# A change to a kernel

A Trainium2 kernel in raw Bass. Each change is traced through the code before it is run; then its result is given, and at the end why.

## The inputs

From the reference program:

~~~python
D_MODEL = 1024
BATCH = 1
SEQ = 512
DEPTH = 1
HEAD_DIM = 64
N_ATTN_HEADS = 8
ATTN_WIDTH = N_ATTN_HEADS * HEAD_DIM
N_CONV_GROUPS = 8
CONV_WIDTH = D_MODEL - ATTN_WIDTH
CONV_K = 3
IN_WIDTH = 3 * ATTN_WIDTH + 3 * CONV_WIDTH
DILATED_BRANCHES = ((128, 1), (512, 4), (2048, 16))
MAX_HALF = max(w // 2 for w, _ in DILATED_BRANCHES)
Q_BLOCK = 128
N_EXPERTS = 32
TOP_K = 4
D_FF = D_MODEL
SWIGLU_ALPHA = 1.702
SWIGLU_LIMIT = 7.0
EXPERT_BLOCK = 256
RMS_EPS = 1e-5
NEG_INF = -1e30
kernel_name = "hybrid_dilated_attn_shortconv_moe_encoder"
_drawn_inputs = setup_inputs
def setup_inputs(seed: int = 0) -> dict:
    key = jax.random.key(seed)
    ks = jax.random.split(key, 16)
    f32 = jnp.float32
    def gain(k, n):
        return jnp.ones((DEPTH, n), f32) + 0.02 * jax.random.normal(k, (DEPTH, n), f32)
    return {
        "x": jax.random.normal(ks[0], (BATCH, SEQ, D_MODEL), f32),
        "mix_norm_g": gain(ks[1], D_MODEL),
        "w_in": jax.random.normal(ks[2], (DEPTH, D_MODEL, IN_WIDTH), f32) * D_MODEL ** -0.5,
        "conv_w": jax.random.normal(ks[3], (DEPTH, CONV_K, CONV_WIDTH), f32) * CONV_K ** -0.5,
        "attn_out_norm_g": gain(ks[4], ATTN_WIDTH),
        "conv_out_norm_g": gain(ks[5], CONV_WIDTH),
        "w_out": jax.random.normal(ks[6], (DEPTH, D_MODEL, D_MODEL), f32) * D_MODEL ** -0.5,
        "ffn_norm_g": gain(ks[7], D_MODEL),
        "w_router": jax.random.normal(ks[8], (DEPTH, D_MODEL, N_EXPERTS), f32) * D_MODEL ** -0.5,
        "b_router": 0.01 * jax.random.normal(ks[9], (DEPTH, N_EXPERTS), f32),
        "w_gate_up": jax.random.normal(ks[10], (DEPTH, N_EXPERTS, D_MODEL, 2 * D_FF), f32) * D_MODEL ** -0.5,
        "b_gate_up": 0.01 * jax.random.normal(ks[11], (DEPTH, N_EXPERTS, 2 * D_FF), f32),
        "w_down": jax.random.normal(ks[12], (DEPTH, N_EXPERTS, D_FF, D_MODEL), f32) * D_FF ** -0.5,
        "b_down": 0.01 * jax.random.normal(ks[13], (DEPTH, N_EXPERTS, D_MODEL), f32),
        "final_norm_g": jnp.ones((D_MODEL,), f32) + 0.02 * jax.random.normal(ks[14], (D_MODEL,), f32),
    }
def setup_inputs(seed=0):
    import zlib
    import numpy as np
    out = dict(_drawn_inputs(seed))
    spreads = {}
    factors = {'b_gate_up': 8.0, 'b_down': 8.0, 'final_norm_g': 2.873}
    for name, (base, spread) in spreads.items():
        noise = np.random.default_rng([zlib.crc32(name.encode()), seed]).standard_normal(out[name].shape)
        drawn = base * np.exp(spread * noise) if base else spread * noise
        out[name] = __import__('jax').numpy.asarray(drawn.astype(out[name].dtype))
    for name, factor in factors.items():
        out[name] = (out[name] * factor).astype(out[name].dtype)
    return out
~~~

## The kernel

This version passes the check below. Parts that the changes do not touch are left out, as marked.

~~~python
from contextlib import ExitStack
import math
import concourse.bass as bass
from concourse import mybir
P = 128
F32 = mybir.dt.float32
F32R = mybir.dt.float32r
I32 = mybir.dt.int32
U32 = mybir.dt.uint32
ALU = mybir.AluOpType
ACT = mybir.ActivationFunctionType
AX = mybir.AxisListType
SEQ, D_MODEL = 512, 1024
TT = SEQ // P
KD = D_MODEL // P
HEADS, HEAD_DIM = 8, 64
AW = HEADS * HEAD_DIM
CW = D_MODEL - AW
NA, NC_ = AW // P, CW // P
BRANCHES = ((128, 1), (512, 4), (2048, 16))
E, TOPK = 32, 4
D_FF = D_MODEL
EPS = 1e-5
LIMIT, ALPHA = 7.0, 1.702
CHUNK = 2048
RAW_FRONT, SPLIT_FRONT = 4, 2
RAW = 12
GU_CHUNKS = D_MODEL // P
DN_CHUNKS = D_FF // (2 * P)
JOB = GU_CHUNKS + DN_CHUNKS
IN_FLIGHT = 3
BODY = 1
TURNS = BODY * JOB // RAW
FIRST = 2
TILE = 96
GROUP = 32
GROUPS = TILE // GROUP
ENGINES = 16
RUN = TILE // ENGINES
QUARTER = D_MODEL // 4
COLS = P // GROUP
ROUNDS = -(-SEQ // TILE)
PLACES = (ROUNDS + 1) * E
ROWS = TILE * PLACES
NONE = 65535
MASKED = -1e30
def front_chunks():
    q, k, v, gb, gc, u = (AW // P * i for i in range(6))
    qk = [("qk", q + p, k + p) for p in range(NA)]
    conv = [("conv", gb, gc), ("conv", u, u + 1), ("conv", gb + 1, gc + 1),
            ("conv", u + 2, u + 3), ("conv", gb + 2, gc + 2), ("conv", gb + 3, gc + 3)]
    return [qk[0], ("v", v, v + 1), ("v", v + 2, v + 3), qk[1], conv[0], qk[2], conv[1], qk[3],
            conv[2], conv[3], conv[4], conv[5]]
CONV_TILES = [("gb", 0), ("gc", 0), ("u", 0), ("u", 1), ("gb", 1), ("gc", 1),
              ("u", 2), ("u", 3), ("gb", 2), ("gc", 2), ("gb", 3), ("gc", 3)]
CONV_DONE = [2, 5, 9, 11]
def build(nc, x, mix_norm_g, w_in, conv_w, attn_out_norm_g, conv_out_norm_g, w_out, ffn_norm_g,
          w_router, b_router, w_gate_up, b_gate_up, w_down, b_down, final_norm_g, out):
    chunks = front_chunks()
    N_IN = len(chunks)
    N_FRONT = N_IN + D_MODEL // (2 * P)
    tiles_of = [TT if c[0] == "v" else 2 for c in chunks]
    first_tile = [sum(tiles_of[:i]) for i in range(N_IN + 1)]
    xn_rows = nc.dram_tensor("xn_rows", (SEQ, D_MODEL), F32, kind="Internal").ap()
    lists = nc.dram_tensor("lists", (ROWS, 2), U32, kind="Internal").ap()
    sum_rows = nc.dram_tensor("sum_rows", (SEQ, D_MODEL), F32, kind="Internal").ap()
    ctx = ExitStack()
    def sb(name, shape, dt=F32):
        return ctx.enter_context(nc.sbuf_tensor(name, shape, dt))
    def sem(name):
        return ctx.enter_context(nc.semaphore(name))
    def overlay(offset, *tensors):
        with ExitStack() as c:
            if offset:
                c.enter_context(nc.sbuf_tensor(f"before_{tensors[0][0]}", [P, offset // 4], F32))
            got = [c.enter_context(nc.sbuf_tensor(n, s, d)) for n, s, d in tensors]
        return got if len(got) > 1 else got[0]
    with ctx:
        raw01 = sb("raw01", [P, RAW_FRONT, CHUNK])
        with ExitStack() as front_only:
            hi01 = front_only.enter_context(nc.sbuf_tensor("hi01", [P, SPLIT_FRONT, CHUNK], F32R))
            lo01 = front_only.enter_context(nc.sbuf_tensor("lo01", [P, SPLIT_FRONT, CHUNK], F32R))
        raw_g = sb("raw_g", [P, 2 * SPLIT_FRONT, CHUNK])
# ... lines 84 to 107 left out
        K, W = 1024, 896
        merged = overlay(0, ("merged", [P, KD, SEQ], F32))
        sq_x = overlay(0, ("sq_x", [P, D_MODEL], F32))
        xnT_hi, xnT_lo = overlay(16 * K, ("xnT_hi", [P, KD, SEQ], F32R), ("xnT_lo", [P, KD, SEQ], F32R))
        qk_hi, qk_lo = overlay(48 * K, ("qk_hi", [P, 2, 2, SEQ], F32R), ("qk_lo", [P, 2, 2, SEQ], F32R))
        v_sb = overlay(64 * K, ("v_sb", [P, TT, AW], F32))
        x_sb = overlay(64 * K, ("x_sb", [P, TT, D_MODEL], F32))
        probs, pT = overlay(80 * K, ("probs", [P, TT, SEQ], F32), ("pT", [P, 2, TT, SEQ], F32))
        diff, step4, step16, seen, seen_b, seen_c = overlay(
            80 * K, ("diff", [P, W], I32), ("step4", [P, W], I32), ("step16", [P, W], I32),
            ("seen", [P, W], F32), ("seen_b", [P, W], F32), ("seen_c", [P, W], F32))
        absd, log_m, bias_h, gb_sb, gc_sb, u_sb, z_sb, sq_sb, tap = overlay(
            104 * K, ("absd", [P, W], F32), ("log_m", [P, W], F32), ("bias_h", [P, 2, W], F32),
            ("gb_sb", [P, SEQ], F32), ("gc_sb", [P, SEQ], F32), ("u_sb", [P, 2, SEQ], F32),
            ("z_sb", [P, SEQ + 2], F32), ("sq_sb", [P, 2, SEQ], F32), ("tap", [P, SEQ], F32))
        mT_hi, mT_lo = overlay(16 * K, ("mT_hi", [P, KD, SEQ], F32R), ("mT_lo", [P, KD, SEQ], F32R))
        x1 = overlay(48 * K, ("x1", [P, TT, D_MODEL], F32))
        x1T = overlay(64 * K, ("x1T", [P, KD, SEQ], F32))
        xn = x1
        sq_x1 = overlay(126 * K, ("sq_x1", [P, D_MODEL], F32))
        pick_1, chosen_p = overlay(64 * K, ("pick_1", [P, TT, TILE], F32), ("chosen_p", [P, TT, TOPK, E], F32))
        pick, iota_n = overlay(28 * K, ("pick", [P, TT, TILE], F32), ("iota_n", [P, TILE], F32))
        empty = overlay(88 * K, ("empty", [P, ROWS // P * 2], U32))
        (logits, top_v, top_i, top_f, gexp, gsum, chosen, mask, rank, dest_f, dest, entry,
         iota_e, turn_f, part_i, part_f, before, cnt_f, token, token_1) = overlay(
            92 * K, ("logits", [P, TT, E], F32), ("top_v", [P, TT, 8], F32), ("top_i", [P, TT, 8], U32),
            ("top_f", [P, TT, TOPK], F32), ("gexp", [P, TT, TOPK], F32), ("gsum", [P, 2, TT], F32),
            ("chosen", [P, TT, TOPK, E], F32), ("mask", [P, TT, E], F32), ("rank", [P, TT, E], F32),
            ("dest_f", [P, TT * TOPK], F32), ("dest", [P, TT * TOPK], U32),
            ("entry", [P, TT * TOPK, 2], U32), ("iota_e", [P, E], F32), ("turn_f", [P, TT * TOPK], F32),
            ("part_i", [P, TT * TOPK], I32), ("part_f", [P, TT * TOPK], F32),
            ("before", [P, P], F32), ("cnt_f", [P, 4], F32),
            ("token", [P, TT], F32), ("token_1", [P, TT], F32))
        raw_b = overlay(32 * K, ("raw_b", [P, 2, CHUNK], F32))
        token_row, last_pick = overlay(0, ("token_row", [P, SEQ], F32), ("last_pick", [P, SEQ], F32))
        xT, aT, x_got = overlay(16 * K, ("xT", [P, KD, TILE], F32), ("aT", [P, KD, TILE], F32),
                                ("x_got", [P, D_MODEL], F32))
        gate_in, lin_in, sig_in = overlay(
            48 * K, ("gate_in", [P, GROUPS, QUARTER], F32), ("lin_in", [P, GROUPS, QUARTER], F32),
            ("sig_in", [P, GROUPS, QUARTER], F32))
        y_out, raw_c, raw_d = overlay(64 * K, ("y_out", [P, D_MODEL], F32), ("raw_c", [P, 2, CHUNK], F32),
                                      ("raw_d", [P, 1, CHUNK], F32))
        b_dn, b_row, b_gu, raw_a, raw_e = overlay(98 * K, ("b_dn", [P, 2 * D_FF], F32), ("b_row", [P, 2, QUARTER], F32),
                                     ("b_gu", [P, 2, QUARTER], F32), ("raw_a", [P, 2, CHUNK], F32),
                                     ("raw_e", [P, 1, CHUNK], F32))
        g_fin_row = overlay(92 * K, ("g_fin_row", [P, D_MODEL], F32))
        with ExitStack() as expert_banks:
            gu_bank = expert_banks.enter_context(nc.psum_tensor("gu_bank", [P, GROUPS, 512], F32))
        with ExitStack() as final_banks:
            fin_bank = final_banks.enter_context(nc.psum_tensor("fin_bank", [P, 8, 512], F32))
        bank = [ctx.enter_context(nc.psum_tensor(f"bank{i}", [P, 512], F32)) for i in range(8)]
# ... lines 159 to 161 left out
        g_mix_loaded = sem("g_mix_loaded")
        front_loaded = [sem(f"front_loaded{i}") for i in range(RAW_FRONT)]
        consts_made = sem("consts_made")
        bits_ready, bias_ready = sem("bits_ready"), sem("bias_ready")
# ... lines 166 to 184 left out
        mT_hi_ready, mT_lo_ready = sem("mT_hi_ready"), sem("mT_lo_ready")
# ... lines 186 to 201 left out
        b_gu_spread, b_dn_spread = sem("b_gu_spread"), sem("b_dn_spread")
        w_loaded = [sem(f"w_loaded{i}") for i in range(RAW)]
        w_used = sem("w_used")
        gather_list_loaded, x_gathered = sem("gather_list_loaded"), sem("x_gathered")
        x_got_cleared = sem("x_got_cleared")
        got_turned, xT_ready = sem("got_turned"), sem("xT_ready")
        gu_taken, gate_clamped, lin_clamped = sem("gu_taken"), sem("gate_clamped"), sem("lin_clamped")
        sig_ready, lin_gated, act_ready = sem("sig_ready"), sem("lin_gated"), sem("act_ready")
        aT_ready, b_row_cleared = sem("aT_ready"), sem("b_row_cleared")
        y_taken, y_ready = sem("y_taken"), sem("y_ready")
        scatter_list_loaded, y_stored = sem("scatter_list_loaded"), sem("y_stored")
        g_fin_loaded = sem("g_fin_loaded")
        token_row_made, last_list_taken = sem("token_row_made"), sem("last_list_taken")
        last_token_made, last_pick_made, fin_ready = sem("last_token_made"), sem("last_pick_made"), sem("fin_ready")
        sum_ready = sem("sum_ready")
        sum_loaded = [sem(f"sum_loaded{t}") for t in range(TT)]
        ss_f_ready, var_f_ready, std_f_ready = sem("ss_f_ready"), sem("var_f_ready"), sem("std_f_ready")
        rstd_f_ready, out_ready, out_stored = sem("rstd_f_ready"), sem("out_ready"), sem("out_stored")
        def raw_slot(m):
            for ring in (raw01, raw_a, raw_d, raw_b, raw_e, raw_c):
                if m < ring.shape[1]:
                    return ring[:, m, :]
                m -= ring.shape[1]
        def gu_chunk(n, i):
            return i if n == 0 else n * JOB - DN_CHUNKS + i
        def dn_chunk(n, i):
            return n * JOB + 2 * GU_CHUNKS + i
        def last_dn_chunk(i):
            return FIRST * JOB - DN_CHUNKS + i
        def later(first, b, step):
            return first if isinstance(b, int) and b == 0 else b * step + first
        assert BODY * JOB == TURNS * RAW
        def expert(j):
            return j % E if isinstance(j, int) else j & (E - 1)
        def round_(j):
            return j // E if isinstance(j, int) else j >> (E.bit_length() - 1)
        def fixed(eng, value):
            return value if isinstance(value, int) else eng.snap(eng.to_reg(value))
        def job_no(eng, n, b):
            return fixed(eng, later(n, b, BODY))
        def turns_of(eng, b):
            return [fixed(eng, later(16 * (turn + 1), b, 16 * TURNS)) for turn in range(TURNS + 2)]
        def is_split(i):
            return next(c[0] for n, c in enumerate(chunks) if i < first_tile[n + 1]) == "qk"
        def conv_tile(c):
            return [t for i in range(N_IN) if chunks[i][0] == "conv" for t in range(first_tile[i], first_tile[i + 1])][c]
        def splits_to(i):
            return sum(is_split(n) for n in range(i + 1))
        def front_loads(s):
            return 32 * (s // RAW_FRONT + (s % RAW_FRONT != 0))
        def first_half(ring, n):
            return ring[:, 0, :].rearrange("p (k two n) -> p k two n", k=KD, two=2)[:, :, n, :]
        def bodies(eng):
            eng.wait_ge(extra_ready, 1)
            extra = eng.value_load(extra_sb[0:1, 0:1], min_val=0, max_val=ROUNDS - 1)
            jobs = extra * E + (E - FIRST + BODY - 1)
            return eng.snap(jobs if BODY == 1 else (jobs * 171) >> 9)
        def wait_used(eng, s):
            if s < N_IN:
                eng.wait_ge(proj_ready, first_tile[s + 1])
            elif (s - N_IN) % 2 == 0:
                eng.wait_ge(mix_half_used, (s - N_IN) // 2 + 1)
            else:
                eng.wait_ge(mix_ready, 2 * TT * ((s - N_IN) // 2 + 1))
        block = ctx.enter_context(nc.Block())
        @block.sync
        def _(sp):
# ... lines 269 to 271 left out
            for s in range(N_FRONT):
                if s >= RAW_FRONT:
                    sp.wait_ge(front_hi, s - RAW_FRONT + 1)
                    sp.wait_ge(front_lo, s - RAW_FRONT + 1)
                slot = raw01[:, s % RAW_FRONT, :]
                for n in range(2):
                    if s < N_IN:
                        c = chunks[s][1 + n]
                        src = w_in_v[:, :, c * P:(c + 1) * P]
                        dst = slot.rearrange("p (k two n) -> p k two n", k=KD, two=2)[:, :, n, :]
                    else:
                        c = 2 * (s - N_IN) + n
                        src, dst = w_out[0, c * P:(c + 1) * P, :], slot[:, n * D_MODEL:(n + 1) * D_MODEL]
                    sp.dma_start(dst, src).then_inc(first_loaded[n] if s == 0 else front_loaded[s % RAW_FRONT], 16)
            def load_gu(e, i, m, b, turns):
                wait_slot(m, b, turns)
                sp.dma_start(raw_slot(m % RAW), w_gate_up[0, e, i * P:(i + 1) * P, :]).then_inc(w_loaded[m % RAW], 16)
            def load_dn(e, i, m, b, turns):
                wait_slot(m, b, turns)
                sp.dma_start(raw_slot(m % RAW),
                             w_down[0, e].rearrange("(p i h) n -> i p (h n)", p=P, i=DN_CHUNKS)[i])\
                  .then_inc(w_loaded[m % RAW], 16)
            def wait_slot(m, b, turns):
                used = fixed(sp, later(m - (RAW - 1), b, BODY * JOB)) if m >= RAW else 0
                if m >= RAW:
                    sp.wait_ge(w_used, used)
                    return
                if m < RAW_FRONT:
                    s = N_IN + m
                    sp.wait_ge(front_hi, s + 1)
                    sp.wait_ge(front_lo, s + 1)
                elif m == RAW_FRONT:
                    sp.wait_ge(conv_ready, NC_)
                    sp.wait_ge(sq_attn_summed, NA)
                    sp.wait_ge(sq_conv_summed, NC_)
                    sp.wait_ge(scores_taken, HEADS * TT)
                elif m == RAW_FRONT + 2:
                    sp.wait_ge(lists_emptied, 16)
                elif m == RAW_FRONT + 3:
                    wait_used(sp, N_FRONT - 1)
                elif m == RAW_FRONT + 5:
                    sp.wait_ge(ss_1_ready, TT)
                elif m == RAW_FRONT + 6:
                    sp.wait_ge(router_ready, TT)
            def job(n, b=0):
                j, turns = job_no(sp, n, b), turns_of(sp, b)
                e, before_e = fixed(sp, expert(j)), fixed(sp, expert(j - 1))
                for i in range(GU_CHUNKS):
                    load_gu(e, i, gu_chunk(n, i), b, turns)
                for i in range(DN_CHUNKS):
                    load_dn(before_e, i, dn_chunk(n - 1, i), b, turns)
            for i in range(GU_CHUNKS):
                load_gu(0, i, i, 0, turns_of(sp, 0))
            job(1)
            count = bodies(sp)
            with sp.Fori(0, count) as b:
                for n in range(FIRST, FIRST + BODY):
                    job(n, b)
            turns = turns_of(sp, count)
            last_e = fixed(sp, expert(later(FIRST - 1, count, BODY)))
            for i in range(DN_CHUNKS):
                load_dn(last_e, i, last_dn_chunk(i), count, turns)
            sp.wait_ge(extra_ready, 1)
            sp.wait_ge(lists_ready, 16 * TT * TOPK)
            sp.dma_start(g_fin_row[:, :], final_norm_g.partition_broadcast(P)).then_inc(g_fin_loaded, 16)
            stored = fixed(sp, later((FIRST - 1) * 16, count, BODY * 16))
            used = fixed(sp, later(gu_chunk(FIRST - 1, GU_CHUNKS - 1) + 1, count, BODY * JOB))
            sp.wait_ge(y_stored, stored)
            sp.wait_ge(w_used, used)
            for t in range(TT):
                sp.dma_start(raw01[:, t, 0:D_MODEL], sum_rows[t * P:(t + 1) * P, :]).then_inc(sum_loaded[t], 16)
            for t in range(TT):
                sp.wait_ge(out_ready, t + 1)
                sp.dma_start(out[0, t * P:(t + 1) * P, :], raw01[:, t, 0:D_MODEL]).then_inc(out_stored, 16)
            sp.wait_ge(out_stored, 16 * TT)
        @block.gpsimd
        def _(pool):
            steps = 0
            def made(ins):
                nonlocal steps
                steps += 1
                ins.then_inc(pool_step, 1)
                pool.wait_ge(pool_step, steps)
            pool.memset(ones[:, :], 1.0).then_inc(ones_made, 1)
            pool.memset(ident[:, :], 0.0).then_inc(ident_cleared, 1)
            pool.iota(diff[:, :], pattern=[[-1, W]], base=(TT - 1) * P, channel_multiplier=1).then_inc(consts_made, 1)
            pool.memset(z_sb[:, :], 0.0).then_inc(consts_made, 1)
            assert BRANCHES[2][0] // 2 >= SEQ
            pool.wait_ge(bits_ready, 3)
            made(pool.tensor_scalar(seen_b[:, :], step16[:, :], 0, None, ALU.is_equal))
# ... lines 362 to 371 left out
            def bias(h):
                slope = 2.0 ** (-8.0 * (h + 1) / HEADS)
                if h >= 2:
                    pool.wait_ge(scores_taken, (h - 1) * TT)
                made(pool.tensor_scalar(bias_h[:, h % 2, :], absd[:, :], -slope * HEAD_DIM ** 0.5, None, ALU.mult))
                pool.tensor_tensor(bias_h[:, h % 2, :], bias_h[:, h % 2, :], log_m[:, :], ALU.add)\
                    .then_inc(bias_ready, 1)
# ... lines 379 to 389 left out
            def convolve(c):
                dst = merged[:, NA + c, :]
                pool.wait_ge(proj_taken, conv_tile(CONV_DONE[c]) + 1)
                made(pool.tensor_tensor(z_sb[:, 1:SEQ + 1], gc_sb[:, :], u_sb[:, c % 2, :], ALU.mult))
                made(pool.tensor_scalar(dst, z_sb[:, 0:SEQ], conv_c[:, 0, c:c + 1], None, ALU.mult))
                for i in (1, 2):
                    made(pool.tensor_scalar(tap[:, :], z_sb[:, i:SEQ + i], conv_c[:, i, c:c + 1], None, ALU.mult))
                    made(pool.tensor_tensor(dst, dst, tap[:, :], ALU.add))
                pool.tensor_tensor(dst, dst, gb_sb[:, :], ALU.mult).then_inc(conv_ready, 1)
                pool.wait_ge(conv_ready, c + 1)
# ... lines 400 to 431 left out
            def list_at(j):
                return fixed(pool, j * 2)
            def take_list(dst, words, at, done):
                pool.tensor_copy(dst[0:TILE, 0:words], lists_sb[0:TILE, bass.ds(at, words)]).then_inc(done, 1)
            def gather(j):
                at, taken, turned = list_at(j), fixed(pool, j - 1), fixed(pool, j * 2)
                pool.wait_ge(x_gathered, j * 16 - 16)
                take_list(gather_list, 1, at, gather_list_loaded)
                pool.wait_ge(xn_stored, 16 * TT)
                pool.wait_ge(gather_list_loaded, taken)
                pool.wait_ge(got_turned, turned)
                gather_rows()
            def gather_rows():
                pool.indirect_dma_start(out=x_got[0:TILE, :], out_offset=None, in_=xn_rows,
                                        in_offset=bass.IndirectOffsetOnAxis(ap=gather_list[0:TILE, 0:1], axis=0),
                                        bounds_check=last_token, oob_is_err=False).then_inc(x_gathered, 16)
            def scatter(j, after):
                pool.wait_ge(y_ready, fixed(pool, j + 1))
                then = after()
                pool.wait_ge(x1_stored, 16 * TT)
                pool.wait_ge(lists_ready, 16 * TT * TOPK)
                pool.indirect_dma_start(out=sum_rows, in_=y_out[0:TILE, :], in_offset=None,
                                        out_offset=bass.IndirectOffsetOnAxis(ap=scatter_list[0:TILE, 0:1], axis=0),
                                        bounds_check=last_token, oob_is_err=False,
                                        compute_op=ALU.add).then_inc(y_stored, 16)
                return then
            def spread_dn():
                pool.partition_broadcast(b_dn[:, 0:D_FF], b_dn[0:1, 0:D_FF]).then_inc(b_dn_spread, 1)
            def take_scatter_list(j, at):
                if not (isinstance(j, int) and j == 0):
                    pool.wait_ge(y_stored, j * 16)
                take_list(scatter_list, 2, at, scatter_list_loaded)
# ... lines 464 to 466 left out
            gather_rows()
            last_place = pool.to_reg(ROWS - 1)
            pool.wait_ge(lists_emptied, 16)
            pool.wait_ge(entry_made, 1)
            pool.wait_ge(entry_ready, 1)
            for n in range(TT * TOPK):
                pool.indirect_dma_start(out=lists, out_offset=bass.IndirectOffsetOnAxis(ap=dest[:, n:n + 1], axis=0),
                                        in_=entry[:, n, :], in_offset=None, bounds_check=last_place,
                                        oob_is_err=False).then_inc(lists_ready, 16)
            pool.wait_ge(lists_ready, 16 * TT * TOPK)
            pool.dma_start(lists_sb[0:TILE, :], lists.rearrange("(s j) c -> s (j c)", s=TILE)).then_inc(lists_held, 16)
            pool.wait_ge(lists_held, 16)
            pool.iota(token_row[:, :], pattern=[[1, SEQ]], base=0, channel_multiplier=0,
                      allow_small_or_imprecise_dtypes=True).then_inc(token_row_made, 1)
            def job(n, b=0):
                j = job_no(pool, n, b)
                gather(j + 1)
                if n > 1:
                    dn_loads = scatter(j - 2, lambda: fixed(pool, j * 16))
                else:
                    dn_loads = j * 16
                pool.wait_ge(b_dn_loaded, dn_loads)
                at = list_at(j - 1)
                spread_dn()
                take_scatter_list(j - 1, at)
            job(1)
            count = bodies(pool)
            with pool.Fori(0, count) as b:
                for n in range(FIRST, FIRST + BODY):
                    job(n, b)
            end = fixed(pool, later(FIRST, count, BODY))
            dn_loads = fixed(pool, later(FIRST * 16, count, BODY * 16))
            stored = fixed(pool, later(FIRST * 16 - 16, count, BODY * 16))
            at = scatter(end - 2, lambda: list_at(end - 1))
            take_list(last_list, 2, at, last_list_taken)
# ... lines 502 to 507 left out
        def _(act):
# ... lines 509 to 522 left out
            def split_front(s):
                act.wait_ge(front_loaded[s % RAW_FRONT], front_loads(s))
                if s >= SPLIT_FRONT:
                    wait_used(act, s - SPLIT_FRONT)
                act.activation(hi01[:, s % SPLIT_FRONT, :], raw01[:, s % RAW_FRONT, :], ACT.Copy)\
                   .then_inc(front_hi, 1)
            def split_first(n):
                act.wait_ge(first_loaded[n], 16)
                act.activation(first_half(hi01, n), first_half(raw01, n), ACT.Copy)\
                   .then_inc(first_hi if n == 0 else front_hi, 1)
# ... lines 533 to 540 left out
            def take(s, n):
                i, kind = first_tile[s] + n, chunks[s][0]
                if kind != "qk":
                    return
                act.wait_ge(proj_ready, i + 1)
                act.activation(qk_hi[:, chunks[s][1] % 2, n, :], bank[i % 2][:, :], ACT.Copy).then_inc(proj_hi_ready, 1)
# ... lines 547 to 551 left out
            def take_pair(p):
                act.wait_ge(pair_ready, p + 1)
                act.activation(merged[:, p, :], bank[6][:, :], ACT.Copy).then_inc(pair_taken, 1)
                act.wait_ge(pair_taken, p + 1)
                if p:
                    act.wait_ge(sq_attn_summed, p)
                act.activation(sq_sb[:, 0, :], merged[:, p, :], ACT.Square).then_inc(sq_attn_ready, 1)
            def square_conv(c):
                act.wait_ge(conv_ready, c + 1)
                if c:
                    act.wait_ge(sq_conv_summed, c)
                act.activation(sq_sb[:, 1, :], merged[:, NA + c, :], ACT.Square).then_inc(sq_conv_ready, 1)
            for h in range(HEADS):
                s = 3 + h
# ... lines 566 to 585 left out
            def load_bias_gu(j):
                if isinstance(j, int) and j == 0:
                    act.wait_ge(b_row_cleared, 1)
                else:
                    act.wait_ge(b_gu_spread, j)
                row = b_gate_up[0, bass.ds(fixed(act, expert(j)), 1), :]
                act.dma_start(b_row[0:P:GROUP, :, :], row.rearrange("o (two q n) -> (o q) two n", two=2, q=COLS))\
                   .then_inc(b_gu_loaded, 16)
            def load_bias_dn(j):
                if not (isinstance(j, int) and j == 0):
                    act.wait_ge(y_taken, j)
                act.dma_start(b_dn[0:1, 0:D_FF], b_down[0, bass.ds(fixed(act, expert(j)), 1), :])\
                   .then_inc(b_dn_loaded, 16)
            wait_used(act, N_IN - 1)
            act.wait_ge(params_loaded, 16 * 9)
            def split_merged(k):
                if k >= NA:
                    act.wait_ge(conv_ready, k - NA + 1)
                act.activation(mT_hi[:, k, :], merged[:, k, :], ACT.Copy, scale=g_merge[:, k:k + 1])\
                   .then_inc(mT_hi_ready, 1)
            act.wait_ge(pair_taken, NA)
            for k in range(NA):
# ... lines 608 to 619 left out
            def square_x1(t):
                act.wait_ge(mix_taken, TT * 2 + 2 * t + 2)
                act.dma_start(sum_rows[t * P:(t + 1) * P, :], x1[:, t, :]).then_inc(x1_stored, 16)
                if t:
                    act.wait_ge(ss_1_ready, t)
                act.activation(sq_x1[:, :], x1[:, t, :], ACT.Square, accum_out=ss_1[:, t:t + 1])\
                   .then_inc(ss_1_ready, 1)
            def take_x1T(t):
                act.wait_ge(x1_turned, 2 * t + 1)
                act.activation(x1T[:, 0:TT, t * P:(t + 1) * P],
                               bank[2 * t][:, :].rearrange("p (k n) -> p k n", k=TT), ACT.Copy)\
                   .then_inc(x1T_act_ready, 1)
# ... lines 632 to 654 left out
            def turned(j, dst, bank_ready, ready):
                for g in range(2):
                    act.wait_ge(bank_ready, j * 2 + (g + 1))
                    act.activation(dst[:, g * TT:(g + 1) * TT, :].rearrange("p k n -> p (k n)"), bank[6 + g][:, 0:TT * TILE],
                                   ACT.Copy).then_inc(ready, 1)
            def sigmoid(j):
                act.wait_ge(gate_clamped, j + 1)
                if not (isinstance(j, int) and j == 0):
                    act.wait_ge(act_ready, j)
                act.activation(sig_in[:, :, :], gate_in[:, :, :], ACT.Sigmoid, scale=ALPHA).then_inc(sig_ready, 1)
            def scale_y(j):
                act.wait_ge(scatter_list_loaded, j + 1)
                act.wait_ge(y_taken, j + 1)
                act.activation(y_out[0:TILE, :], y_out[0:TILE, :], ACT.Copy,
                               scale=scatter_list[0:TILE, 1:2].bitcast(F32)).then_inc(y_ready, 1)
            turned(0, xT, got_turned, xT_ready)
            sigmoid(0)
            def job(n, b=0):
                j = job_no(act, n, b)
                load_bias_gu(j)
                if n > 1:
                    scale_y(j - 2)
                    load_bias_dn(j - 1)
                turned(j + 1, xT, got_turned, xT_ready)
                sigmoid(j)
            turned(1, xT, got_turned, xT_ready)
            job(1)
            count = bodies(act)
            with act.Fori(0, count) as b:
                for n in range(FIRST, FIRST + BODY):
                    job(n, b)
            end = fixed(act, later(FIRST, count, BODY))
            scale_y(end - 2)
            load_bias_dn(end - 1)
            act.activation(std_f[:, 0:1], ss_1[:, 0:1], ACT.Sqrt)
            for t in range(TT):
                act.wait_ge(sum_ready, t + 1)
                act.activation(raw01[:, t, D_MODEL:2 * D_MODEL], raw01[:, t, 0:D_MODEL], ACT.Square,
                               accum_out=ss_f[:, t:t + 1]).then_inc(ss_f_ready, 1)
                act.wait_ge(var_f_ready, t + 1)
                act.activation(std_f[:, t:t + 1], std_f[:, t:t + 1], ACT.Sqrt).then_inc(std_f_ready, 1)
        @block.vector
        def _(dve):
            steps = 0
            def did(ins):
                nonlocal steps
                steps += 1
                ins.then_inc(dve_step, 1)
                dve.wait_ge(dve_step, steps)
            place, turned = absd[:, 0:GROUP], absd[:, GROUP:2 * GROUP]
# ... lines 705 to 716 left out
            def distances():
                dve.wait_ge(consts_made, 1)
                dve.tensor_scalar(step4[:, :], diff[:, :], BRANCHES[1][1] - 1, None, ALU.bitwise_and)\
                   .then_inc(bits_ready, 1)
                dve.tensor_scalar(step16[:, :], diff[:, :], BRANCHES[2][1] - 1, None, ALU.bitwise_and)\
                   .then_inc(bits_ready, 1)
                did(dve.tensor_copy(absd[:, :], diff[:, :]))
                dve.scalar_tensor_tensor(absd[:, :], absd[:, :], -1.0, absd[:, :], ALU.mult, ALU.max)\
                   .then_inc(bits_ready, 1)
            def near():
                dve.wait_ge(bits_ready, 3)
                dve.tensor_scalar(seen[:, :], absd[:, :], float(half[0]), None, ALU.is_le).then_inc(near_ready, 1)
                did(dve.tensor_scalar(seen_c[:, :], absd[:, :], float(half[1]), None, ALU.is_le))
                dve.scalar_tensor_tensor(seen_c[:, :], step4[:, :], 0.0, seen_c[:, :], ALU.is_equal, ALU.mult)\
                   .then_inc(near_ready, 1)
            def first_bias():
                dve.wait_ge(log_m_made, len(BRANCHES) - 1)
                dve.scalar_tensor_tensor(bias_h[:, 0, :], absd[:, :], -2.0 ** (-8.0 / HEADS) * HEAD_DIM ** 0.5,
                                         log_m[:, :], ALU.mult, ALU.add).then_inc(first_bias_ready, 1)
# ... lines 736 to 744 left out
            def split_front(s):
                dve.wait_ge(front_hi, s + 1)
                dve.wait_ge(front_loaded[s % RAW_FRONT], front_loads(s))
                if s >= SPLIT_FRONT:
                    wait_used(dve, s - SPLIT_FRONT)
                dve.tensor_tensor(lo01[:, s % SPLIT_FRONT, :], raw01[:, s % RAW_FRONT, :],
                                  hi01[:, s % SPLIT_FRONT, :], ALU.subtract).then_inc(front_lo, 1)
            def split_first(n):
                dve.wait_ge(first_loaded[n], 16)
                dve.wait_ge(first_hi if n == 0 else front_hi, 1)
                dve.tensor_tensor(first_half(lo01, n), first_half(raw01, n), first_half(hi01, n), ALU.subtract)\
                   .then_inc(first_lo if n == 0 else front_lo, 1)
# ... lines 757 to 827 left out
            def split_merged(k):
                dve.wait_ge(mT_hi_ready, k + 1)
                dve.scalar_tensor_tensor(mT_lo[:, k, :], merged[:, k, :], g_merge[:, k:k + 1], mT_hi[:, k, :],
                                         ALU.mult, ALU.subtract).then_inc(mT_lo_ready, 1)
            for k in range(NA):
                split_merged(k)
# ... lines 834 to 856 left out
            def add_conv(t):
                for n in range(2):
                    dve.wait_ge(mix_ready, 2 * TT + 2 * t + n + 1)
                    dve.wait_ge(mix_taken, 2 * TT)
                    dst = x1[:, t, n * 512:(n + 1) * 512]
                    dve.scalar_tensor_tensor(dst, bank[2 * t + n][:, :], rstd_g[:, 2 * t + 1:2 * t + 2], dst,
                                             ALU.mult, ALU.add).then_inc(mix_taken, 1)
            def take_x1T(t):
                dve.wait_ge(x1_turned, 2 * t + 2)
                dve.tensor_copy(x1T[:, TT:KD, t * P:(t + 1) * P],
                                bank[2 * t + 1][:, :].rearrange("p (k n) -> p k n", k=TT)).then_inc(x1T_dve_ready, 1)
# ... lines 868 to 875 left out
            dve.wait_ge(ss_1_ready, TT)
            dve.tensor_scalar(std_1, ss_1, 1.0 / D_MODEL, EPS, ALU.mult, ALU.add).then_inc(var_1_ready, 1)
            dve.wait_ge(std_1_ready, 1)
            dve.reciprocal(rstd_1, std_1).then_inc(rstd_1_ready, 1)
# ... lines 880 to 894 left out
            def gain_xn(t):
                dve.wait_ge(xn_scaled, t + 1)
                dve.tensor_tensor(xn[:, t, :], xn[:, t, :], g_ffn_row[:, :], ALU.mult).then_inc(xn_dve_ready, 1)
# ... lines 898 to 947 left out
            def spread_gu():
                dve.stream_shuffle(b_gu[:, :, :], b_row[:, :, :], [0] * GROUP).then_inc(b_gu_spread, 1)
# ... lines 950 to 964 left out
            def gate(j):
                dve.wait_ge(gate_clamped, j + 1)
                dve.wait_ge(lin_clamped, j + 1)
                dve.scalar_tensor_tensor(lin_in[:, :, :], lin_in[:, :, :], 1.0, gate_in[:, :, :],
                                         ALU.add, ALU.mult)\
                   .then_inc(lin_gated, 1)
                dve.wait_ge(lin_gated, j + 1)
                dve.wait_ge(sig_ready, j + 1)
                dve.tensor_tensor(lin_in[:, :, :], lin_in[:, :, :], sig_in[:, :, :], ALU.mult).then_inc(act_ready, 1)
            def turn_act(j, used):
                dve.wait_ge(act_ready, j + 1)
                for i in range(DN_CHUNKS):
                    if not (isinstance(j, int) and j == 0):
                        dve.wait_ge(w_used, used[i])
                    dve.transpose(aT[:, 2 * i:2 * i + 2, :].rearrange("p k (r t) -> p k r t", r=GROUPS),
                                  lin_in[:, :, :].rearrange("p r (f k) -> p k r f", k=KD)[:, 2 * i:2 * i + 2])\
                       .then_inc(aT_ready, 1)
# ... lines 982 to 1000 left out
            def job(n, b=0):
                j = job_no(dve, n, b)
                gu_loads = fixed(dve, j * 16 + 16)
                dve.wait_ge(b_gu_loaded, gu_loads)
                done = [fixed(dve, later(dn_chunk(n - 1, i) + 1, b, BODY * JOB)) for i in range(DN_CHUNKS)]
                spread_gu()
                clamp(j, later(gu_chunk(n, GU_CHUNKS - 1) + 1, b, BODY * JOB))
                gate(j)
                turn_act(j, done)
                take_y(j - 1, done[-1])
            job(1)
            count = bodies(dve)
            with dve.Fori(0, count) as b:
                for n in range(FIRST, FIRST + BODY):
                    job(n, b)
            end = fixed(dve, later(FIRST, count, BODY))
            dve.wait_ge(last_list_taken, 1)
            dve.tensor_copy(last_token[0:TILE, :], last_list[0:TILE, 0:1]).then_inc(last_token_made, 1)
            dve.wait_ge(last_token_made, 1)
            dve.wait_ge(token_row_made, 1)
            dve.tensor_scalar(last_pick[0:TILE, :], token_row[0:TILE, :], last_token[0:TILE, 0:1],
                              last_list[0:TILE, 1:2].bitcast(F32), ALU.is_equal, ALU.mult).then_inc(last_pick_made, 1)
            take_y(end - 1, later(FIRST * JOB, count, BODY * JOB), 6)
            dve.wait_ge(g_fin_loaded, 16)
            def add_last(t):
                dve.wait_ge(sum_loaded[t], 16)
                dve.wait_ge(fin_ready, t + 1)
                row = raw01[:, t, 0:D_MODEL].rearrange("p (two n) -> p two n", two=2)
                dve.tensor_tensor(row, row, fin_bank[:, 2 * t:2 * t + 2, :], ALU.add).then_inc(sum_ready, 1)
            add_last(0)
            for t in range(TT):
                if t < TT - 1:
                    add_last(t + 1)
                dve.wait_ge(ss_f_ready, t + 1)
                dve.tensor_scalar(std_f[:, t:t + 1], ss_f[:, t:t + 1], 1.0 / D_MODEL, EPS, ALU.mult, ALU.add)\
                   .then_inc(var_f_ready, 1)
                dve.wait_ge(std_f_ready, t + 1)
                dve.reciprocal(rstd_f[:, t:t + 1], std_f[:, t:t + 1]).then_inc(rstd_f_ready, 1)
                dve.wait_ge(rstd_f_ready, t + 1)
                row = raw01[:, t, 0:D_MODEL]
                dve.scalar_tensor_tensor(row, row, rstd_f[:, t:t + 1], g_fin_row[:, :], ALU.mult, ALU.mult)\
                   .then_inc(out_ready, 1)
        @block.tensor
        def _(pe):
            def product(dst, a_hi, a_lo, b_hi, b_lo, start, stop):
                pe.matmul(dst, a_hi, b_hi, start=start, stop=False)
                pe.matmul(dst, a_hi, b_lo, start=False, stop=False)
                return pe.matmul(dst, a_lo, b_hi, start=False, stop=stop)
            for t in range(TT):
                if t == 0:
                    pe.wait_ge(ident_made, P // GROUP)
                pe.wait_ge(x_scaled, t + 1)
# ... lines 1053 to 1056 left out
            def project(s, n, first=0, last=KD):
                i = first_tile[s] + n
                if i == 0:
                    pe.wait_ge(first_lo, 1)
                elif n == 0 or i == 1:
                    pe.wait_ge(front_lo, s + 1)
                if i >= 2:
# ... lines 1064 to 1082 left out
            def attend(p):
                if p:
                    pe.wait_ge(pair_taken, p)
                pe.wait_ge(pT_act_ready, (p + 1) * TT)
                pe.wait_ge(pT_dve_ready, (p + 1) * TT)
                for c in range(TT):
                    for half in range(2):
                        h = 2 * p + half
                        ins = pe.matmul(bank[6][half * HEAD_DIM:(half + 1) * HEAD_DIM, :],
                                        v_sb[:, c, h * HEAD_DIM:(h + 1) * HEAD_DIM], pT[:, half, c, :],
                                        start=c == 0, stop=c == TT - 1)
                ins.then_inc(pair_ready, 1)
            def sum_squares(k, ready, number, summed):
                pe.wait_ge(ready, number)
                for t in range(TT):
                    ins = pe.matmul(bank[7][:, t * KD + k:t * KD + k + 1],
                                    sq_sb[:, 0 if k < NA else 1, t * P:(t + 1) * P], ones[:, 0:1], start=True, stop=True)
                ins.then_inc(summed, 1)
# ... lines 1101 to 1136 left out
            def turn_x1(t):
                pe.wait_ge(mix_taken, 2 * TT + 2 * t + 2)
                for g in range(2):
                    for k in range(TT):
                        ins = pe.transpose(bank[2 * t + g][:, k * P:(k + 1) * P],
                                           x1[:, t, (g * TT + k) * P:(g * TT + k + 1) * P], ident[:, :])
                    ins.then_inc(x1_turned, 1)
            def route(t):
                pe.wait_ge(x1T_act_ready, t + 1)
                pe.wait_ge(x1T_dve_ready, t + 1)
                for k in range(KD):
                    ins = pe.matmul(bank[2 * t][:, 0:E], x1T[:, k, t * P:(t + 1) * P], w_r[:, k, :],
                                    start=k == 0, stop=k == KD - 1)
                ins.then_inc(router_ready, 1)
            for half in range(2):
# ... lines 1152 to 1154 left out
                for c in range(2):
# ... lines 1156 to 1158 left out
                    pe.wait_ge(front_lo, s + 1)
                    pe.wait_ge(mT_lo_ready, 4 * half + 2 * c + 2)
                    for t in range(TT):
                        for n in range(2):
# ... lines 1163 to 1200 left out
            for t in range(TT):
# ... lines 1202 to 1206 left out
                for k in range(KD):
# ... lines 1208 to 1210 left out
                    if t == TT - 1 and k % TT == TT - 1:
                        ins.then_inc(got_turned, 1)
                if t == 1:
                    pe.wait_ge(pick_1_ready, 1 + TT)
# ... lines 1215 to 1218 left out
            def transpose_got(j):
                pe.wait_ge(x_gathered, j * 16)
                turn(x_got, got_turned)
            def turn(src, done):
                for g in range(2):
                    for k in range(TT):
                        ins = pe.transpose(bank[6 + g][:, k * TILE:(k + 1) * TILE],
                                           src[0:TILE, (g * TT + k) * P:(g * TT + k + 1) * P],
                                           ident[0:TILE, 0:TILE])
                    ins.then_inc(done, 1)
            def gate_up(m, i, loads):
                pe.wait_ge(w_loaded[m % RAW], loads)
                w = raw_slot(m % RAW)
                first, last = i == 0, i == GU_CHUNKS - 1
                w = w.rearrange("p (two q n) -> p q two n", two=2, q=COLS)
                for r in range(GROUPS):
                    for c in range(COLS):
                        ins = pe.matmul(gu_bank[c * GROUP:(c + 1) * GROUP, r, :], xT[:, i, r * GROUP:(r + 1) * GROUP],
                                        w[:, c], start=first, stop=last)
                ins.then_inc(w_used, 1)
            def down(m, i, loads, first_bank=4):
                pe.wait_ge(w_loaded[m % RAW], loads)
                w = raw_slot(m % RAW)
                for h in range(2):
# ... lines 1243 to 1258 left out
            def job(n, b=0):
                j, turns = job_no(pe, n, b), turns_of(pe, b)
                pe.wait_ge(gu_taken, j)
                pe.wait_ge(xT_ready, j * 2 + 2)
                for i in range(GU_CHUNKS):
                    m = gu_chunk(n, i)
                    gate_up(m, i, turns[m // RAW])
                pe.wait_ge(aT_ready, fixed(pe, j * DN_CHUNKS))
                transpose_got(j + 1)
                if n > 1:
                    pe.wait_ge(y_taken, j - 1)
                for i in range(DN_CHUNKS):
                    m = dn_chunk(n - 1, i)
                    down(m, i, turns[m // RAW])
# ... lines 1273 to 1280 left out
            for i in range(DN_CHUNKS):
                m = last_dn_chunk(i)
                pe.wait_ge(aT_ready, fixed(pe, later((FIRST - 1) * DN_CHUNKS + i + 1, count, BODY * DN_CHUNKS)))
                down(m, i, turns[m // RAW], 6)
            taken = fixed(pe, later(FIRST, count, BODY))
# ... lines 1286 to 1293 left out
_INS = ['x', 'mix_norm_g', 'w_in', 'conv_w', 'attn_out_norm_g', 'conv_out_norm_g', 'w_out', 'ffn_norm_g',
        'w_router', 'b_router', 'w_gate_up', 'b_gate_up', 'w_down', 'b_down', 'final_norm_g']
_OUTS = [((1, SEQ, D_MODEL), 'float32')]
def kernel(**inputs):
# ... lines 1298 to 1303 left out
    for name in _INS:
        a = _np.ascontiguousarray(inputs[name])
        arrays[f"in_{name}_dram"] = a
        args.append(nc.dram_tensor(f"in_{name}_dram", a.shape, _mybir.dt.from_np(a.dtype), kind="ExternalInput").ap())
    for i, (shape, dtype) in enumerate(_OUTS):
        dt = _mybir.dt.from_np(_np.dtype(dtype))
        args.append(nc.dram_tensor(f"out_{i}_dram", shape, dt, kind="ExternalOutput").ap())
# ... lines 1311 to 1314 left out
~~~

## The check

Each version is built for the chip and then run in the instruction-level simulator with its race detector on. The run must end, and the outputs must be finite and agree with the reference within bounds. A version can fail by a data race, a semaphore race, a deadlock, NaN or inf, wrong values, a read of memory that it has not written, or a refusal by the build. The simulator fills memory that was never written with NaN and refuses most reads of bytes that still belong to an earlier tile. The race detector takes semaphore waits and drains, with what follows from them, as order. Queue order serves between TensorE's matmuls and transposes, except in the row-tile case below; on another engine it does not order a compute instruction's write after an earlier compute instruction's read, whatever the distance. It also counts as data races, when nothing orders them, two engines on one PSUM bank and 32-partition quadrant, reads included; two matmuls from different row tiles of one tiling mode into one bank and quadrant; and two Pool instructions in which different Q7 cores both read or both write the same 16 partitions, the cores being counted from each operand's start partition. A wait on an engine's compute instruction covers its earlier compute instructions. Most reads of SBUF or PSUM bytes last written under another tensor's name are refused, padding included.

## Change 1, to the kernel above

~~~diff
--- before.py
+++ after.py
@@ -24,12 +24,12 @@
 LIMIT, ALPHA = 7.0, 1.702
 CHUNK = 2048
 RAW_FRONT, SPLIT_FRONT = 4, 2
-RAW = 12
+RAW = 18
 GU_CHUNKS = D_MODEL // P
 DN_CHUNKS = D_FF // (2 * P)
 JOB = GU_CHUNKS + DN_CHUNKS
 IN_FLIGHT = 3
-BODY = 1
+BODY = 3
 TURNS = BODY * JOB // RAW
 FIRST = 2
 TILE = 96
@@ -139,7 +139,8 @@
             ("before", [P, P], F32), ("cnt_f", [P, 4], F32),
             ("token", [P, TT], F32), ("token_1", [P, TT], F32))
         raw_b = overlay(32 * K, ("raw_b", [P, 2, CHUNK], F32))
-        token_row, last_pick = overlay(0, ("token_row", [P, SEQ], F32), ("last_pick", [P, SEQ], F32))
+        raw_f = overlay(0, ("raw_f", [P, 2, CHUNK], F32))
+        token_row, last_pick = overlay(57 * K, ("token_row", [P, SEQ], F32), ("last_pick", [P, SEQ], F32))
         xT, aT, x_got = overlay(16 * K, ("xT", [P, KD, TILE], F32), ("aT", [P, KD, TILE], F32),
                                 ("x_got", [P, D_MODEL], F32))
         gate_in, lin_in, sig_in = overlay(
@@ -218,7 +219,7 @@
         ss_f_ready, var_f_ready, std_f_ready = sem("ss_f_ready"), sem("var_f_ready"), sem("std_f_ready")
         rstd_f_ready, out_ready, out_stored = sem("rstd_f_ready"), sem("out_ready"), sem("out_stored")
         def raw_slot(m):
-            for ring in (raw01, raw_a, raw_d, raw_b, raw_e, raw_c):
+            for ring in (raw01, raw_a, raw_d, raw_f, raw_b, raw_g, raw_e, raw_c):
                 if m < ring.shape[1]:
                     return ring[:, m, :]
                 m -= ring.shape[1]
@@ -308,10 +309,13 @@
                 elif m == RAW_FRONT + 2:
                     sp.wait_ge(lists_emptied, 16)
                 elif m == RAW_FRONT + 3:
+                    sp.wait_ge(mT_hi_ready, KD)
+                    sp.wait_ge(mT_lo_ready, KD)
+                elif m == RAW_FRONT + 5:
                     wait_used(sp, N_FRONT - 1)
-                elif m == RAW_FRONT + 5:
+                elif m == RAW_FRONT + 11:
                     sp.wait_ge(ss_1_ready, TT)
-                elif m == RAW_FRONT + 6:
+                elif m == RAW_FRONT + 12:
                     sp.wait_ge(router_ready, TT)
             def job(n, b=0):
                 j, turns = job_no(sp, n, b), turns_of(sp, b)
@@ -476,6 +480,7 @@
             pool.wait_ge(lists_ready, 16 * TT * TOPK)
             pool.dma_start(lists_sb[0:TILE, :], lists.rearrange("(s j) c -> s (j c)", s=TILE)).then_inc(lists_held, 16)
             pool.wait_ge(lists_held, 16)
+            pool.wait_ge(got_turned, 2)
             pool.iota(token_row[:, :], pattern=[[1, SEQ]], base=0, channel_multiplier=0,
                       allow_small_or_imprecise_dtypes=True).then_inc(token_row_made, 1)
             def job(n, b=0):
~~~

### Trace

1. The diff, in order.
   - `RAW` goes from 12 to 18 and `BODY` from 1 to 3. `TURNS` is then 36 // 18 = 2. This touches `w_loaded`, `w_used`, the loop counts and every `m % RAW`.
   - A new `raw_f` takes overlay bytes 0 to 16K. `token_row` and `last_pick` move from 0 to 57K.
   - `raw_slot` gets a new ring order that includes `raw_f` and `raw_g`.
   - `wait_slot` adds waits on `mT_hi_ready` and `mT_lo_ready` at m = 7, and moves the others to m = 9, 15 and 16.
   - Pool gains `pool.wait_ge(got_turned, 2)` before the `token_row` iota.

2. Loop counts. `JOB` is 8 + 4 = 12, and the assert gives 36 == 2 * 18. In `bodies`, extra = 0 gives jobs = 32 - 2 + 2 = 32, and (32 * 171) >> 9 = 10, which is 30 / 3. Extra = 5 gives 192, and 32832 >> 9 = 64, the ceiling of 190 / 3. The highest job is then 193, below `PLACES` = 224. The arithmetic holds.

3. Slot map. `raw01` is 0-3, `raw_a` 4-5, `raw_d` 6, `raw_f` 7-8, `raw_b` 9-10, `raw_g` 11-14, `raw_e` 15 and `raw_c` 16-17, 18 in all. The waits sit at m = 4 (`raw_a`), 6 (`raw_d`), 7 (`raw_f`), 9 (`raw_b`), 15 (`raw_e`) and 16 (`raw_c`), so each moved wait follows its ring.

4. Does `raw_g` at m = 11 need its own wait? It is 32 KiB, the size of `hi01` plus `lo01`, whose scope closed just before it was allocated. `wait_used(sp, 15)` at m = 9 waits for `mix_ready` 2 * 4 * 2 = 16, which PE posts after its last reads of the split front chunks. SP issues m = 11 after that wait. This is covered.

5. Does `raw_f` destroy `merged` early? Bytes 0 to 16K are exactly `merged` (8 * 512 * 4) with `sq_x` inside. The last printed readers are the two `split_merged` functions, on ACT and DVE. SP waits for both semaphores at 8, and a wait on an engine's compute instruction covers its earlier compute instructions. PE itself waits for `mT_lo_ready` 8, so the count is reached. Pool's writes are covered by `conv_ready` at m = 4. None of these producers needs an expert load, so no cycle forms.

6. Is 57K free for `token_row` and `last_pick`? `gate_in`, `lin_in` and `sig_in` are 3 KiB each from 48K and end at 57K. The new pair ends at 61K, and `y_out` starts at 64K. `x1`/`xn` held 48K to 64K before. PE's first gather posts `got_turned` twice, at t = 3 with k = 3 and k = 7. Pool now waits for 2 before writing.
   The transfers that store `xn` must be ordered before the first `gather_rows()` on Pool, which reads `xn_rows`; the lines just ahead of it are left out. DVE writes `last_pick` after `token_row_made`. The printed lines show no conflict here, and PE's first gather precedes its wait for Pool's gather, so the added wait forms no visible cycle.

7. Steady-state ring. PE uses chunks in ascending order: 0-7, 8-15, 16-19, 20-27, and so on. A load of chunk m >= 18 waits for `w_used` m - 17, meaning chunk m - 18 has been used. First reuse: m = 18 waits for 1. In the body, the last m is `dn_chunk(3, 3)` = 55, giving turn 55 // 18 = 3, and `turns_of` has TURNS + 2 = 4 entries. For m = 20 the turn is 1, waiting for 32 + 32b, which is the second load of slot 2 at b = 0. Each slot has one load outstanding, so these waits are sound.

8. The tail reuses `raw01` for something else. Which slots do the final chunks occupy? With c = `count`, `last_dn_chunk(i)` is 20..23 + 36c. Since 36 is a multiple of 18, the slots are 2, 3, 4 and 5. Slots 2 and 3 are `raw01[:, 2, :]` and `raw01[:, 3, :]`. Under the former RAW = 12 these chunks had slots 8 to 11, none in `raw01`.

9. What does SP then wait for before overwriting `raw01`?
   `used = fixed(sp, later(gu_chunk(FIRST - 1, GU_CHUNKS - 1) + 1, count, BODY * JOB))`
   This is 15 + 1 + 36c = 16 + 36c, so chunks only through 15 + 36c are known used. `stored` is 16 + 48c, the scatter of job 3c = `end - 2`. That scatter follows `y_ready`, `scale_y` and `y_taken` for job `end - 2`, whose down chunks are 16..19 + 36c. Slots 0 and 1, which hold chunks 18 and 19, are therefore covered through the scatter.

10. Does anything cover chunks 20 and 21 + 36c? Their loads are issued by `load_dn(last_e, ...)` after `w_used` >= 3 + 36c and 4 + 36c, incrementing `w_loaded[2]` and `w_loaded[3]`. SP never waits on `w_loaded`. PE reads them in `down(m, i, turns[m // RAW], 6)` once `aT_ready` for the last job arrives. Consumption would raise `w_used` to 21 and 22 + 36c, yet SP asks for 16 + 36c only. `y_stored` concerns the previous job, so it carries no order after PE's reads of the final two. The waits on `extra_ready` and `lists_ready` are far older.

11. SP next issues `sp.dma_start(raw01[:, t, 0:D_MODEL], sum_rows[...])` for t = 2 and 3. Each writes the first 4 KiB per partition of a slot that also receives a `w_down` chunk and is read by PE. Both transfers come from SP, but the Trainium skill's DMA page says same-queue transfers are not ordered in completion; the full semaphore increment is the order available. The two writes are unordered, and so are PE's read and the second write. `fin_ready` and `sum_loaded` are waited on by DVE only after the write, so they do not help. The SP tail is printed whole, leaving no unseen wait.

12. Remaining places. `g_fin_row` at 92K touches no new ring. Six more semaphores are taken, and their full total is partly in omitted lines. The omitted `down` body cannot add a wait to SP.

13. Weighing: the ring arithmetic, `raw_f`, `raw_g` and the moved row hold up in the printed lines. The tail does not: the residual-sum loads for t = 2 and 3 share bytes with the last down-projection weights without order, on every schedule. Corrupted values could also follow, but the race detector should report the conflict first. The forecast is a data race.

Verdict before the run: it fails with a data race (chance of passing: 4 in 100).

### Result

The version failed with a data race.

~~~text
RaceCondition: Single-core race (core 0)
WRITE(raw01) without proper synchronization with prior op READ(raw01) which is PE instruction #7602, but this WRITE is only synchronized with PE instructions through #7599. The current op is SDMA packets on HWDGE queue of SP (qSPDynamicHW) engines 0,1,2,3,4,5,6,7,8,9,10,11,12,13,14,15 (#423 on engine 0).
Prior Instruction I-5309 :  PE Matmult out=[dt.float32@bank6_set+32768:[[512, 32], [1, 256]]] in=[dt.float32@raw01_set+4096:[[8192, 128], [1, 256]], dt.float32@aT_set+64:[[768, 128], [1, 32]]] start_tensor_calc=True stop_tensor_calc=False tile_size=(128, 32) tile_position=(0, 64) 
Current Instruction I-710 :  SP DMACopy out=[dt.float32@raw01_set+4096:[[8192, 128], [1, 1024]]] in=[dt.float32@sum_rows_set+262144:[[1024, 128], [1, 1024]]] queue=qSPDynamicHW mode=Copy oob_is_err=True cce_op=AluOpType.bypass single_packet=False ant_dge_precooked=True  update:S[sum_loaded2]+=16
~~~

## Trying a fix

Steps 8 to 11 found this. Element offset 4096 of raw01 is slot 2, and source offset 262144 is row 256, so the write is t = 2. PE #7602 is the final down matmul into bank6; SP's w_used wait must count chunks 20 to 23 + 36c.

~~~diff
--- before.py
+++ after.py
@@ -340,5 +340,5 @@
             sp.dma_start(g_fin_row[:, :], final_norm_g.partition_broadcast(P)).then_inc(g_fin_loaded, 16)
             stored = fixed(sp, later((FIRST - 1) * 16, count, BODY * 16))
-            used = fixed(sp, later(gu_chunk(FIRST - 1, GU_CHUNKS - 1) + 1, count, BODY * JOB))
+            used = fixed(sp, later(last_dn_chunk(DN_CHUNKS - 1) + 1, count, BODY * JOB))
             sp.wait_ge(y_stored, stored)
             sp.wait_ge(w_used, used)
~~~

SP now waits for w_used at 24 + 36c, which follows the last reads of chunks 20 and 21 in slots 2 and 3. DVE's final take_y is already passed the same count. PE's last down products need only weights that SP has already issued, so no cycle appears. The increment in down is likely attached to its last matmul, in a left-out line. The remaining risk is a second fault at the moved rows or in the longer ring. Chance of passing: 88 in 100.

The patched version passed the check.

The pass confirms that SP's longer `w_used` wait cures the race; the patched version was not run on a chip. The cause says the wait "must count chunks 20 to 23", but 22 + 36c already covers both `raw01` slots. The patch over-orders: all four residual loads follow the last down products, even t = 0 and 1. "need only weights" is false: `down` also follows `aT_ready`. The increment's place was a guess. PE #7602 is not the final `down` matmul: `start_tensor_calc=True` and its read of slot 2 make it a product of the last job's first down chunk, 20 + 36c.

## Why change 1 failed

The deciding rule is the check's own: queue order does not reach across engines, so a write by SP's transfer is ordered after PE's earlier read only by a semaphore wait, with what follows from it. Before the change, the last chunks modulo 12 fell in slots 8 to 11, none of them in `raw01`; that placement protected the tail. On a chip, residual rows could replace weights PE has yet to read (not run).

The trace in hindsight. Steps 8 to 11 decided it: the slot recount, the two SP thresholds and the missing wait. Step 11's further pairs, the t = 3 write and the weight loads against the residual loads, are not in the message; the patched version orders them too, since PE waits for each weight load before its read and SP now waits for those reads. Step 6 rested on left-out lines for the `xn` stores, and step 12 left the semaphore total open; the patched version keeps both, so the check accepts them.

To carry over. When a ring's length or order changes, recompute which slots its last chunks occupy, and check that any later reuse of that memory waits for those chunks' reads, not just for an earlier count.
